# A change to a kernel

A Trainium2 kernel in raw Bass. Each change is traced through the code before it is run; then its result is given, and at the end why.

## The inputs

From the reference program:

~~~python
D_MODEL = 1024
BATCH = 1
SEQ = 1024
DEPTH = 1
DEC_BATCH = 8
DEC_SEQ = 4
PAST_LEN = 8192
PAGE_SIZE = 128
PLE_DIM = 256
GDN_WIDTH = D_MODEL // 2
GDN_HEAD_DIM = 128
GDN_HEADS = GDN_WIDTH // GDN_HEAD_DIM
GDN_QKV_DIM = 3 * GDN_WIDTH
GDN_CONV = 4
GDN_CHUNK = 64
SC_WIDTH = D_MODEL - GDN_WIDTH
SC_CONV = 3
D_FF = 4 * D_MODEL
EPS = 1e-6
OFF_QKV = 0
OFF_A = OFF_QKV + GDN_QKV_DIM
OFF_B = OFF_A + GDN_HEADS
OFF_Z = OFF_B + GDN_HEADS
OFF_SC_B = OFF_Z + GDN_WIDTH
OFF_SC_C = OFF_SC_B + SC_WIDTH
OFF_SC_H = OFF_SC_C + SC_WIDTH
IN_DIM = OFF_SC_H + SC_WIDTH
kernel_name = "hymba_gdn_shortconv_decode_step"
_drawn_inputs = setup_inputs
def setup_inputs(seed: int = 0) -> dict:
    key = jax.random.key(seed)
    ks = jax.random.split(key, 24)
    f32 = jnp.float32
    nrm = lambda k_, shape, scale: jax.random.normal(k_, shape, f32) * scale
    gain = lambda k_, shape: 1.0 + 0.02 * jax.random.normal(k_, shape, f32)
    a_init = jax.random.uniform(ks[10], (DEPTH, GDN_HEADS), f32, 1.0, 16.0)
    dt = jnp.exp(jax.random.uniform(ks[11], (DEPTH, GDN_HEADS), f32, np.log(1e-3), np.log(1e-1)))
    return {
        "x_prompt": nrm(ks[0], (BATCH, SEQ, D_MODEL), 1.0),
        "x_sample": nrm(ks[1], (DEC_BATCH, DEC_SEQ, D_MODEL), 1.0),
        "state_gdn_conv": nrm(ks[2], (DEPTH, DEC_BATCH, GDN_CONV - 1, GDN_QKV_DIM), 1.0),
        "state_gdn": nrm(ks[3], (DEPTH, DEC_BATCH, GDN_HEADS, GDN_HEAD_DIM, GDN_HEAD_DIM), 0.3),
        "state_sc_conv": nrm(ks[4], (DEPTH, DEC_BATCH, SC_CONV - 1, SC_WIDTH), 1.0),
        "p_prompt": nrm(ks[5], (DEPTH, BATCH, SEQ, PLE_DIM), 1.0),
        "p_sample": nrm(ks[6], (DEPTH, DEC_BATCH, DEC_SEQ, PLE_DIM), 1.0),
        "norm_mix": gain(ks[7], (DEPTH, D_MODEL)),
        "w_in": nrm(ks[8], (DEPTH, D_MODEL, IN_DIM), D_MODEL ** -0.5),
        "w_conv_qkv": nrm(ks[9], (DEPTH, GDN_CONV, GDN_QKV_DIM), GDN_CONV ** -0.5),
        "a_log": jnp.log(a_init),
        "dt_bias": dt + jnp.log(-jnp.expm1(-dt)),
        "w_gdn_norm": gain(ks[12], (DEPTH, GDN_HEAD_DIM)),
        "w_conv_sc": nrm(ks[13], (DEPTH, SC_CONV, SC_WIDTH), SC_CONV ** -0.5),
        "w_out": nrm(ks[14], (DEPTH, D_MODEL, D_MODEL), D_MODEL ** -0.5),
        "norm_mlp": gain(ks[15], (DEPTH, D_MODEL)),
        "w_up": nrm(ks[16], (DEPTH, D_MODEL, D_FF), D_MODEL ** -0.5),
        "w_down": nrm(ks[17], (DEPTH, D_FF, D_MODEL), D_FF ** -0.5),
        "norm_ple": gain(ks[18], (DEPTH, D_MODEL)),
        "w_ple_gate": nrm(ks[19], (DEPTH, D_MODEL, D_MODEL), D_MODEL ** -0.5),
        "w_ple_proj": nrm(ks[20], (DEPTH, PLE_DIM, D_MODEL), PLE_DIM ** -0.5),
        "norm_f": gain(ks[21], (D_MODEL,)),
    }
def setup_inputs(seed=0):
    import zlib
    import numpy as np
    out = dict(_drawn_inputs(seed))
    spreads = {}
    factors = {'w_gdn_norm': 8.0, 'norm_mlp': 3.749, 'norm_ple': 8.0, 'norm_f': 2.747}
    for name, (base, spread) in spreads.items():
        noise = np.random.default_rng([zlib.crc32(name.encode()), seed]).standard_normal(out[name].shape)
        drawn = base * np.exp(spread * noise) if base else spread * noise
        out[name] = jnp.asarray(drawn.astype(out[name].dtype))
    for name, factor in factors.items():
        out[name] = (out[name] * factor).astype(out[name].dtype)
    return out
~~~

## The kernel

This version passes the check below. Parts that the changes do not touch are left out, as marked.

~~~python
import concourse.bass as bass
from concourse import mybir
from contextlib import ExitStack
P = 128
D = 1024
KD = D // P
TP = 1024
NB = 8
NT = 4
TS = NB * NT
T = TP + TS
TH = T // 3
NTT = TP // P
H = 4
GW = H * P
QKV = 3 * GW
NQ = QKV // P
SCW = D - GW
NSC = SCW // P
CW = 4
SW = 3
PAD = CW - 1
SEG = PAD + NT
PRE = PAD + TP + NB * SEG
CV = PRE - PAD
FF = 4 * D
FC = 4
NFC = FF // P // FC
PLE = 256
KP = PLE // P
EPS = 1e-6
OFF_A = QKV
OFF_Z = OFF_A + 2 * H
OFF_SB = OFF_Z + GW
OFF_SC = OFF_SB + SCW
OFF_SH = OFF_SC + SCW
QSCALE = float(P) ** -0.5
LEVELS = 7
SQUARE = 5
NPAR = NTT + 1
STEPS = (["begin0", "prep_norm0", "prep_kk0", "prep_norm1", "prep_kk1", "prep_x0", "prep_x1"]
         + [f"{w}{x}_{l}" for l in range(1, LEVELS) for w, x in (("y", 0), ("y", 1), ("z", 0), ("z", 1))]
         + [f"{s}{x}" for x in range(2) for s in ("s_in", "s_solve", "s_out", "s_norm")])
BODY_MM = 4 * KD * 9
FILL = {"begin0": 50, "prep_norm0": 38, "prep_norm1": 38, "prep_kk0": 16, "prep_kk1": 21, "prep_x0": 4, "prep_x1": 2,
# ... lines 46 to 50 left out
def fill_range(step):
    at = sum(FILL[s] for s in STEPS[:STEPS.index(step)])
    return at, at + FILL[step]
def thirds_after(step):
    a, b = fill_range(step)
    return [t for t in range(12) if a < 24 * (t + 1) <= b]
class Signals:
    def __init__(self, sem):
# ... lines 59 to 124 left out
        self.at_made = sem("at_made")
        self.x_updated = sem("x_updated")
        self.ktok_made = sem("ktok_made")
        self.r_vec = sem("r_vec")
# ... lines 129 to 183 left out
def trunk(nc, x_p, x_s, st_qkv, st_gdn, st_sc, p_p, p_s, norm_mix, w_in, w_cq, a_log, dt_bias, w_gn, w_cs,
# ... lines 185 to 187 left out
    ALU, ACT = mybir.AluOpType, mybir.ActivationFunctionType
    MUL, ADD, SUB, MAX, MIN = ALU.mult, ALU.add, ALU.subtract, ALU.max, ALU.min
    ds = bass.ds
    z_dram = nc.dram_tensor("z_spill", (H, P, T), f32, kind="Internal").ap()
    y_dram = nc.dram_tensor("ysc_spill", (NSC * P, T), f32, kind="Internal").ap()
# ... lines 193 to 199 left out
    with ctx:
        def sb(name, shape, dt=f32, scope=ctx):
            return scope.enter_context(nc.sbuf_tensor(name, shape, dt))
        def sem(name):
            return ctx.enter_context(nc.semaphore(name))
# ... lines 205 to 251 left out
        S = sb("S", [P, H, P], scope=mixer)
        Tb = [sb(f"Tb{i}", [P, H, P], scope=mixer) for i in range(5)]
        kn = [sb(f"kn{x}", [P, H, P], scope=mixer) for x in range(2)]
        AT = [sb(f"AT{x}", [P, H, P], scope=mixer) for x in range(2)]
        PT = [sb(f"PT{x}", [P, H, P], scope=mixer) for x in range(2)]
        qg = [sb(f"qg{x}", [P, H, P], scope=mixer) for x in range(2)]
        X = [sb(f"X{x}", [P, H, P], scope=mixer) for x in range(2)]
        XT = [sb(f"XT{x}", [P, H, P], scope=mixer) for x in range(2)]
# ... lines 260 to 285 left out
        pg = [ctx.enter_context(nc.psum_tensor(f"pg{i}", [P, 512], f32)) for i in range(3)]
        bk = [ctx.enter_context(nc.psum_tensor(f"bk{i}", [P, 512], f32)) for i in range(5)]
# ... lines 288 to 291 left out
        sm = Signals(sem)
        def at(base, p=0, step=1):
            return base if isinstance(p, int) and p == 0 else p * step + base
        def twelfths(b, p, q):
            return at(12 * b + q, p, 24)
        def cols(n):
            return slice(n * TH, (n + 1) * TH)
        def tokens(t):
            return P if t < NTT else TS
        def heads(ap):
            return ap.rearrange("p (h t) -> p h t", h=H)
        def spread(ap, n):
            return ap[:, :, None].to_broadcast([ap.shape[0], ap.shape[1], n])
        def samples(ap):
            return ap[:, PAD + TP:PRE].rearrange("p (b s) -> p b s", s=SEG)
        def sample_cv(ap):
            return samples(ap)[:, :, 0:NT]
        def flat(ap):
            return ap[:, :, :].rearrange("p h t -> p (h t)")
        SMALL = H * TS
        def hsmall(ap):
            return ap.rearrange("p (h t) -> p h t", h=H)
        U_QKV, U_B, U_OUT = 1, 1 + NQ, 1 + NQ + 16
        U_MLP = U_OUT + KD
        U_PLE = U_MLP + 8 * NFC
        N_UNITS = U_PLE + 10
        def up_unit(c):
            return U_MLP if c == 0 else U_MLP + 4 + 8 * (c - 1)
        def down_unit(c):
            return U_MLP + 8 * (c + 1) if c < NFC - 1 else U_MLP + 8 * NFC - 4
        MLP_ORDER = [("up", 0)]
# ... lines 323 to 326 left out
        LAST_TILES = (range(0, 2), range(2, 5), range(5, NTT + 1))
        def last_product(hf, g):
            return (g // 3, g % 3) if hf == 0 else (g % 4, g // 4)
        WIDE = 2 * P
        CHAIN_ABS, CHAIN_LOG_A, CHAIN_G = 3, 20, 23
        PARAMS = 16 * (6 + CW + SW)
        ZEROED = 5
        STATES_OUT = 16 * (1 + 6 + 2)
        MASKS = 1
# ... lines 336 to 338 left out
            def load_w(b, p, src, kt):
                if b >= 2 or not isinstance(p, int):
                    sp.wait_ge(sm.w_lo_made, at(b - 1, p, 2))
                dst = w_raw[b % 2][:, :, :].rearrange("p (k d) m -> p k (d m)", k=kt)
                sp.dma_start(dst, src).then_inc(raw_in[b % 2], 16)
# ... lines 344 to 354 left out
            def load(dst, src):
                sp.dma_start(dst, src, allow_slow_non_contiguous=True).then_inc(sm.params_in, 16)
# ... lines 357 to 390 left out
            sp.dma_start(XT[1][:, :, TS:2 * TS], y_dram[:, TP:T].rearrange("(h p) t -> p h t", p=P)) \
                .then_inc(sm.zs_loaded, 16)
            for i in range(NSC):
                part = rest if i < NSC - 1 else slice(0, TP)
                sp.dma_start(qkv[:, H + i, part], y_dram[i * P:(i + 1) * P, part]).then_inc(sm.yt_loaded, 16)
            for i in range(H):
                sp.dma_start(qkv[:, 2 * H + i, rest], z_dram[i, :, rest]).then_inc(sm.zt_loaded, 16)
            sp.wait_ge(sm.s_updated, 4 * (NTT + 1))
            sp.dma_start(os_p[0, 0].rearrange("h d e -> d h e"), S[:, :, :]).then_inc(sm.states_out, 16)
            sp.wait_ge(sm.so_copied, 4)
            for i, buf in enumerate((kn[1], AT[1], PT[1])):
                f = slice(i * GW, (i + 1) * GW)
                flat = buf[:, :, :].rearrange("p h t -> p (h t)")
                sp.dma_start(oc_p[0, 0, :, f], flat[0:PAD, :]).then_inc(sm.states_out, 16)
                sp.dma_start(oc_s[0, :, :, f].rearrange("b w f -> (b w) f"),
                             flat[PAD:PAD * (NB + 1), :]).then_inc(sm.states_out, 16)
            flat = qg[1][:, :, :].rearrange("p h t -> p (h t)")
            sp.dma_start(osc_p[0, 0], flat[0:2, :]).then_inc(sm.states_out, 16)
            sp.dma_start(osc_s[0].rearrange("b w f -> (b w) f"), flat[2:2 * (NB + 1), :]) \
                .then_inc(sm.states_out, 16)
            sp.wait_ge(sm.o_made, NTT + 2)
            def load_xcol(x, i):
                f = ds(i * WIDE + x * P, P)
                sp.dma_start(x_col[x][:, 0:NTT, :], x_p[0].rearrange("(t p) d -> p t d", p=P)[:, :, f]) \
                    .then_inc(xcol_in[x], 16)
                sp.dma_start(x_col[x][0:TS, NTT, :], x_s.rearrange("b t d -> (b t) d")[:, f]) \
                    .then_inc(xcol_in[x], 16)
            for x in range(2):
                f = slice(x * P, (x + 1) * P)
                sp.dma_start(x_col[x][:, 0:NTT, :], x_p[0].rearrange("(t p) d -> p t d", p=P)[:, :, f]) \
                    .then_inc(xcol_in[x], 16)
                sp.dma_start(x_col[x][0:TS, NTT, :], x_s.rearrange("b t d -> (b t) d")[:, f]) \
                    .then_inc(xcol_in[x], 16)
            for h in range(H):
                sp.wait_ge(sm.s_out_made, 2 * (h + 1))
                sp.dma_start(os_s[0, :, h, :, :].rearrange("b d e -> d b e"), S_in[:, h, :, :]) \
                    .then_inc(sm.sample_states_out, 16)
            sp.wait_ge(sm.sample_states_out, 16 * H)
            with sp.Fori(1, KD // 2) as i:
                for x in range(2):
                    load_w(U_OUT + x, i, wout_v[:, :, ds(i * WIDE + x * P, P)], KD)
                    sp.wait_ge(sm.xcol_turned, at(x - 1, i, 2))
                    load_xcol(x, i)
            for kind, c in MLP_ORDER:
                if kind == "up":
                    with sp.Fori(0, FC // 2) as i:
                        for x in range(2):
                            load_w(up_unit(c) + x, i, wup_v[:, :, ds(i * WIDE + (c * FC + x) * P, P)], KD)
                else:
                    with sp.Fori(0, 2) as i:
                        for x in range(2):
                            load_w(down_unit(c) + x, i,
                                   wdn_v[:, c * FC:(c + 1) * FC, ds(i * 2 * WIDE + x * WIDE, WIDE)], FC)
            for hf in range(2):
                with sp.Fori(0, 2) as i:
                    for x in range(2):
                        load_w(U_PLE + 5 * hf + x, i,
                               wg_v[:, :, ds(i * WIDE + (4 * hf + x) * P, P)], KD)
                load_w(U_PLE + 5 * hf + 4, 0, wp_v[:, :, hf * 4 * P:(hf + 1) * 4 * P], KP)
                if hf == 0:
                    sp.wait_ge(sm.mm_done, 12 * U_PLE)
                    for t in range(NTT + 1):
                        src = p_p[0, 0, t * P:(t + 1) * P, :] if t < NTT else p_s[0].rearrange("b t d -> (b t) d")
                        sp.dma_start(p_tok[t][0:tokens(t), :], src).then_inc(sm.p_loaded, 16)
            for t in range(NTT + 1):
                sp.wait_ge(sm.y_act, t + 1)
                sp.wait_ge(sm.y_dve, t + 1)
                dst = y_p[0, t * P:(t + 1) * P, :] if t < NTT else y_s.rearrange("b t d -> (b t) d")
                sp.dma_start(dst, y_tok[t % 3][0:tokens(t), :]).then_inc(y_sent[t % 3], 16)
            for i in range(3):
                sp.wait_ge(y_sent[i], 16 * 3)
        @block.tensor
        def _(pe):
            mm, turn = nc.tensor.matmul, nc.tensor.transpose
            def group(b, p, q, s, bank, terms):
                if 12 * b + q - 2 * s > 0:
                    pe.wait_ge(sm.evacuated, twelfths(b, p, q - 2 * s))
                for i, (w, a) in enumerate(terms):
                    last = mm(pg[bank][:, 0:TH], w, a, start=i == 0, stop=i == len(terms) - 1)
                last.then_inc(sm.mm_done, s)
            def panel_ready(b, p):
                pe.wait_ge(sm.w_lo_made, at(b + 1, p, 2))
            def parts(slot, kt, d, hi, lo, n):
                wh = w_hi[slot][:, :, :].rearrange("p (k d) m -> p k d m", k=kt)
                wl = w_lo[slot][:, :, :].rearrange("p (k d) m -> p k d m", k=kt)
                out = []
                for k in range(kt):
                    out += [(wh[:, k, d, :], hi[:, k, cols(n)]), (wh[:, k, d, :], lo[:, k, cols(n)]),
                            (wl[:, k, d, :], hi[:, k, cols(n)])]
                return out
            def unit(b, p, kt, hi, lo, ready=None, banks_out=None, then=None):
                panel_ready(b, p)
                per = KD // kt
                for d in range(per):
                    for n in range(3):
                        if ready is not None and d == 0:
                            pe.wait_ge(*ready(n))
                        if banks_out is not None and d == 0:
                            pe.wait_ge(sm.evacuated, banks_out[n])
                        s = 4 // per
                        group(b, p, (3 * d + n) * s, s, n, parts(b % 2, kt, d, hi, lo, n))
                        if then is not None and d == 0 and n == 1:
                            then()
            pe.wait_ge(sm.consts_made, 3)
            for t in range(NTT + 1):
                n = tokens(t)
                pe.wait_ge(x_loaded[t], 16)
                for hf in range(2):
                    i = 2 * t + hf
                    if i >= 4:
                        pe.wait_ge(sm.xw_made, i - 3)
                    for k in range(4):
                        f = slice((4 * hf + k) * P, (4 * hf + k + 1) * P)
                        last = turn(bk[i % 4][:, k * P:k * P + n], x_tok[t][0:n, f], ident[0:n, 0:n])
                    last.then_inc(sm.x_turned, 1)
                if t in (4, 7):
                    whole = 3 if t == 4 else 6
                    pe.wait_ge(sm.xlo_even, whole)
                    pe.wait_ge(sm.xlo_odd, whole)
                    panel_ready(0, 0)
                    g = (t - 4) // 3
                    group(0, 0, 4 * g, 4, g, parts(0, KD, 0, act_hi, act_lo, g))
            pe.wait_ge(sm.states_in, 32)
            for j in range(NQ):
                turn(bk[4][:, j * 24:(j + 1) * 24], st_in[:, j * P:(j + 1) * P], ident[0:24, 0:24])
            for j in range(NSC):
                last = turn(bk[4][:, 288 + j * 16:288 + (j + 1) * 16], sc_in[:, j * P:(j + 1) * P],
                            ident[0:16, 0:16])
            last.then_inc(sm.st_turned, 1)
            pe.wait_ge(sm.xlo_even, NTT + 1)
            pe.wait_ge(sm.xlo_odd, NTT + 1)
            group(0, 0, 8, 4, 2, parts(0, KD, 0, act_hi, act_lo, 2))
            pe.wait_ge(sm.rdiag_made, 3)
            pe.wait_ge(sm.xw_made, 2 * (NTT + 1))
            mm(bk[0][:, :], ones[:, :], Tb[0][:, :, :], start=True, stop=True)
            mm(bk[1][:, :], ones[:, :], Tb[1][:, :, :], start=True, stop=True)
            mm(bk[2][:, 0:TS], ones[0:TS, :], Tb[2][0:TS, 0, 0:TS], start=True, stop=True) \
                .then_inc(sm.r_spread, 1)
            pe.wait_ge(sm.evacuated, 12)
            pe.wait_ge(sm.r_ready, 3)
            for t in range(NTT + 1):
                last = turn(bk[0][0:tokens(t), t * 8:(t + 1) * 8], cv[0][0:8, t * P:t * P + tokens(t)],
                            ident[0:8, 0:8])
            last.then_inc(sm.ab_turned, 1)
            with pe.Fori(0, NQ // 2) as i:
                for x in range(2):
                    unit(U_QKV + x, i, KD, act_hi, act_lo)
            pe.wait_ge(sm.chain, CHAIN_LOG_A)
            pe.wait_ge(sm.masks_made, MASKS)
            mm(bk[0][:, 0:32], m_inc[:, :], log_a[:, 0:NTT, :], start=True, stop=True)
            mm(bk[0][0:TS, 32:36], m_smp[:, :], log_a[0:TS, NTT, :], start=True, stop=True)
            mm(bk[0][0:TS, 36:40], m_blk[:, :], log_a[0:TS, NTT, :], start=True, stop=True) \
                .then_inc(sm.g_summed, 1)
            with pe.Fori(0, NSC) as j:
                def fill(step):
                    a, b = fill_range(step)
                    for i in range(a, b):
                        m, r = divmod(i, KD * 9)
                        n, r = divmod(r, KD * 3)
                        if r == 0:
                            if n == 0:
                                panel_ready(U_B + m, 2 * j)
                            pe.wait_ge(sm.evacuated, twelfths(U_B + m, 2 * j, 4 * n - 8))
                        k, r = divmod(r, 3)
                        slot = (U_B + m) % 2
                        w = (w_hi, w_hi, w_lo)[r][slot][:, k, :]
                        last = mm(pg[n][:, 0:TH], w, (act_hi, act_lo, act_hi)[r][:, k, cols(n)],
                                  start=k == 0 and r == 0, stop=k == KD - 1 and r == 2)
                        if k == KD - 1 and r == 2:
                            last.then_inc(sm.mm_done, 4)
                def per_head(f):
                    for h in range(H):
                        last = f(h, slice(h * P, (h + 1) * P))
                    return last
                fill("begin0")
                for x in range(2):
                    c1 = 2 * j + x + 1
                    pe.wait_ge(sm.squared, 2 * c1)
                    if x == 0:
                        pe.wait_ge(sm.o_made, 2 * j + 1)
                    else:
                        pe.wait_ge(sm.at_made, 2 * j + 1)
                    mm(bk[0][:, :], ones[:, :], Tb[0][:, :, :], start=True, stop=True)
                    mm(bk[1][:, :], ones[:, :], Tb[1][:, :, :], start=True, stop=True)
                    pe.wait_ge(sm.diag_made, c1)
                    mm(bk[2][:, :], ones[:, :], X[x][:, :, :], start=True, stop=True) \
                        .then_inc(sm.norms_summed, 1)
                    fill(f"prep_norm{x}")
                    pe.wait_ge(sm.qk_made, 2 * c1)
                    per_head(lambda h, s: mm(bk[0][:, s], kn[x][:, h, :], kn[x][:, h, :], start=True, stop=True))
                    per_head(lambda h, s: mm(bk[1][:, s], kn[x][:, h, :], Tb[4][:, h, :], start=True, stop=True)) \
                        .then_inc(sm.kk_made, 1)
                    fill(f"prep_kk{x}")
                for x in range(2):
                    fill(f"prep_x{x}")
                for l in range(1, LEVELS):
                    for x in range(2):
                        n1 = at(2 * (l - 1) + x + 1, j, 12)
                        pe.wait_ge(sm.lt_made, n1)
                        pe.wait_ge(sm.x_copied if l == 1 else sm.x_updated,
                                   at(x + 1, j, 2) if l == 1 else at(4 * (l - 2) + 2 * x + 2, j, 22))
                        per_head(lambda h, s: mm(bk[x][:, s], Tb[2 + x][:, h, :], X[x][:, h, :],
                                                 start=True, stop=True)).then_inc(sm.y_mm, 1)
                        fill(f"y{x}_{l}")
                    for x in range(2):
                        zb, ztb = (bk[2], bk[3]) if x == 0 else (bk[4], bk[1])
                        pe.wait_ge(sm.ycopy_made, at(2 * (l - 1) + x + 1, j, 12))
                        if l < LEVELS - 1:
                            last = per_head(lambda h, s: mm(zb[:, s], XT[x][:, h, :], Tb[x][:, h, :],
                                                            start=True, stop=True))
                        if l >= SQUARE:
                            last = per_head(lambda h, s: mm(ztb[:, s], Tb[x][:, h, :], XT[x][:, h, :],
                                                            start=True, stop=True))
                        last.then_inc(sm.z_mm, 1)
                        fill(f"z{x}_{l}")
                for x in range(2):
                    c1 = 2 * j + x + 1
                    pe.wait_ge(sm.v_staged, c1)
                    pe.wait_ge(sm.x_updated, at(21 + x, j, 22))
                    pe.wait_ge(sm.s_updated, at(4 * x + 4, j, 8))
                    per_head(lambda h, s: turn(bk[4][:, s], kn[x][:, h, :], ident[:, :]))
                    per_head(lambda h, s: turn(bk[3][:, s], X[x][:, h, :], ident[:, :]))
                    per_head(lambda h, s: mm(bk[2][:, s], kn[x][:, h, :], S[:, h, :], start=True, stop=True)) \
                        .then_inc(sm.in_mm, 1)
                    fill(f"s_in{x}")
                    pe.wait_ge(sm.r_vec, 4 * c1)
                    if x == 1:
                        pe.wait_ge(sm.o_rs_made, 4 * j + 1)
                    per_head(lambda h, s: mm(bk[0][:, s], XT[x][:, h, :], Tb[0][:, h, :], start=True, stop=True)) \
                        .then_inc(sm.solve_mm, 1)
                    fill(f"s_solve{x}")
                    pe.wait_ge(sm.qg_made, 2 * j + x + 2)
                    pe.wait_ge(sm.vnew_made, c1)
                    pe.wait_ge(sm.ktok_made, c1)
                    pe.wait_ge(sm.o_made, 2 * j + x + 1)
                    def out_head(h, s):
                        mm(bk[1][:, s], S[:, h, :], qg[x][:, h, :], start=True, stop=False)
                        return mm(bk[1][:, s], Tb[1][:, h, :], PT[x][:, h, :], start=False, stop=True)
                    per_head(out_head)
                    per_head(lambda h, s: mm(bk[3][:, s], Tb[2][:, h, :], Tb[1][:, h, :], start=True, stop=True)) \
                        .then_inc(sm.out_mm, 1)
                    fill(f"s_out{x}")
                    pe.wait_ge(sm.o_squared, c1)
                    mm(bk[0][:, :], ones[:, :], Tb[4][:, :, :], start=True, stop=True).then_inc(sm.onorm_mm, 1)
                    fill(f"s_norm{x}")
            small = slice(0, H * TS)
            def hs(h):
                return slice(h * TS, (h + 1) * TS)
            T4 = [b[:, :, :].rearrange("p h t -> p (h t)") for b in Tb]
            knf, ATf, PTf, XTf, Xf = [b[0][:, :, :].rearrange("p h t -> p (h t)") for b in (kn, AT, PT, XT, X)]
            pe.wait_ge(sm.q_act, 2)
            pe.wait_ge(sm.q_dve, 1)
            pe.wait_ge(sm.o_made, NTT + 1)
            mm(bk[0][:, small], ones[:, :], T4[0][:, small], start=True, stop=True)
            mm(bk[1][:, small], ones[:, :], T4[1][:, small], start=True, stop=True)
            mm(bk[2][:, small], ones[0:TS, :], Xf[0:TS, small], start=True, stop=True).then_inc(sm.q_pe, 1)
            pe.wait_ge(sm.q_dve, 3)
            pe.wait_ge(sm.q_act, 6)
            for h in range(H):
                mm(bk[0][0:TS, hs(h)], knf[:, hs(h)], knf[:, hs(h)], start=True, stop=True)
            for h in range(H):
                mm(bk[1][0:TS, hs(h)], knf[:, hs(h)], T4[4][:, hs(h)], start=True, stop=True)
            for h in range(H):
                last = turn(bk[3][0:TS, h * P:(h + 1) * P], knf[:, hs(h)], ident[:, :])
            last.then_inc(sm.q_pe, 1)
            pe.wait_ge(sm.q_pool, 5)
            for h in range(H):
                last = turn(bk[0][0:TS, 256 + h * TS:256 + (h + 1) * TS], XTf[0:TS, hs(h)], ident[0:TS, 0:TS])
            last.then_inc(sm.q_pe, 1)
            pe.wait_ge(sm.q_dve, 7)
            pe.wait_ge(sm.sin_loaded, 16 * H)
            def against_state(h):
                for b in range(NB):
                    c = (h * NB + b) * 8
                    last = mm(bk[4][:, c:c + 8], S_in[:, h, b, :], T4[0][:, c:c + 8], start=True, stop=True)
                return last
            against_state(0)
            pe.wait_ge(sm.q_act, 9)
            for h in range(H):
                last = mm(bk[1][0:TS, 256 + h * TS:256 + (h + 1) * TS], T4[2][0:TS, hs(h)], Xf[0:TS, hs(h)],
                          start=True, stop=True)
            last.then_inc(sm.q_pe, 1)
            against_state(1)
            pe.wait_ge(sm.q_act, 10)
            for h in range(H):
                last = mm(bk[2][0:TS, hs(h)], T4[3][0:TS, hs(h)], XTf[0:TS, hs(h)], start=True, stop=True)
            last.then_inc(sm.q_pe, 1)
            against_state(2)
            against_state(3).then_inc(sm.q_pe, 1)
            pe.wait_ge(sm.q_dve, 8)
            for h in range(H):
                last = turn(bk[0][0:TS, h * P:(h + 1) * P], T4[1][:, hs(h)], ident[:, :])
            last.then_inc(sm.q_pe, 1)
            pe.wait_ge(sm.mix_lo, H)
            pe.wait_ge(sm.mix_y_lo, NSC)
            panel_ready(U_OUT, 0)
            group(U_OUT, 0, 0, 4, 0, parts(U_OUT % 2, KD, 0, act_hi, act_lo, 0))
            pe.wait_ge(sm.q_dve, 9)
            pe.wait_ge(sm.q_act, 11)
            for h in range(H):
                last = mm(bk[2][0:TS, h * P:(h + 1) * P], XTf[0:TS, hs(h)], T4[3][0:TS, h * P:(h + 1) * P],
                          start=True, stop=True)
            last.then_inc(sm.q_pe, 1)
            pe.wait_ge(sm.q_dve, 10)
            for h in range(H):
                last = mm(bk[1][:, hs(h)], T4[2][0:TS, h * P:(h + 1) * P], PTf[0:TS, hs(h)], start=True, stop=True)
            last.then_inc(sm.q_pe, 1)
            group(U_OUT, 0, 4, 4, 1, parts(U_OUT % 2, KD, 0, act_hi, act_lo, 1))
            pe.wait_ge(sm.q_act, 12)
            mm(bk[0][:, small], ones[:, :], T4[4][:, small], start=True, stop=True).then_inc(sm.onorm_mm, 1)
            def state_product(i):
                pe.wait_ge(sm.q_pool, 6 + i)
                if i >= 4:
                    pe.wait_ge(sm.s_out_made, i - 3)
                mm(bk[i % 4][:, :], T4[0][0:TS, i // 2 * P:(i // 2 + 1) * P], by_seq[i % 4][0:TS, :, :],
                   start=True, stop=True).then_inc(sm.q_pe, 1)
            by_seq = (AT[0], X[0], X[1], Tb[3])
            pe.wait_ge(sm.q_dve, 11)
            pe.wait_ge(sm.q_act, 13)
            for i in range(3):
                state_product(i)
            for i in range(NQ):
                if i % 4 == 0 and i > 0:
                    pe.wait_ge(sm.so_copied, i // 4)
                last = turn(bk[3][0:27, (i % 4) * P:(i % 4 + 1) * P], st_O[:, i, :], ident[:, :])
                if i % 4 == 3:
                    last.then_inc(sm.so_turned, 1)
            pe.wait_ge(sm.so_copied, 3)
            for i in range(NSC):
                last = turn(bk[3][0:18, i * P:(i + 1) * P], sc_O[:, i, :], ident[:, :])
            last.then_inc(sm.so_turned, 1)
            pe.wait_ge(sm.mix_lo, H + 1)
            pe.wait_ge(sm.mix_y_lo, NSC + 1)
            group(U_OUT, 0, 8, 4, 2, parts(U_OUT % 2, KD, 0, act_hi, act_lo, 2))
            pe.wait_ge(sm.so_copied, 4)
            for i in range(3, 2 * H):
                state_product(i)
            pieces = [[(0, 0, 128, 0), (1, 0, 128, 128), (2, 0, 96, 256)],
                      [(2, 96, 128, 0), (3, 0, 128, 32), (4, 0, 128, 160), (5, 0, 64, 288)],
                      [(5, 64, 128, 0), (6, 0, 128, 64), (7, 0, 128, 192), (8, 0, 32, 320)]]
            def out_unit(x, i):
                b = U_OUT + x
                panel_ready(b, i)
                for n in range(3):
                    if not isinstance(i, int) or x > 0:
                        group(b, i, 4 * n, 4, n, parts(b % 2, KD, 0, act_hi, act_lo, n))
                    pe.wait_ge(sm.consts_made, 3)
                    pe.wait_ge(xcol_in[x], at(32, i, 32))
                    for t, a, e, c in pieces[n]:
                        last = turn(bk[n][:, c:c + e - a], x_col[x][a:e, t, :], ident[a:e, a:e])
                    last.then_inc(sm.xcol_turned if n == 2 else sm.xcol_turned3, 1)
            pe.wait_ge(sm.s_out_made, 2 * H)
            for x in range(2):
                out_unit(x, 0)
            with pe.Fori(1, KD // 2) as i:
                for x in range(2):
                    out_unit(x, i)
            def sum_squares():
                for n in range(3):
                    last = mm(bk[n][:, 0:TH], ones[:, :], ssq[:, cols(n)], start=True, stop=True)
                last.then_inc(sm.rms_mm, 1)
            def mlp_sums():
                pe.wait_ge(sm.ssq_added, 2 + 3 * KD)
                pe.wait_ge(sm.evacuated, 12 * U_MLP)
                sum_squares()
            def p_turns():
                pe.wait_ge(sm.p_loaded, 16 * (NTT + 1))
                pe.wait_ge(sm.rms_ready, 6)
                for k in range(KP):
                    for t in range(NTT):
                        turn(bk[2 * k + t // 4][:, (t % 4) * P:(t % 4 + 1) * P],
                             p_tok[t][:, k * P:(k + 1) * P], ident[:, :])
                for k in range(KP):
                    last = turn(bk[4][:, k * TS:(k + 1) * TS], p_tok[NTT][0:TS, k * P:(k + 1) * P],
                                ident[0:TS, 0:TS])
                last.then_inc(sm.p_turned, 1)
            def ple_sums():
                pe.wait_ge(sm.ssq_added, 2 + 6 * KD)
                sum_squares()
            for kind, c in MLP_ORDER:
                u = up_unit(c) if kind == "up" else down_unit(c)
                if kind == "up" and c == 0:
                    for i in range(FC // 2):
                        for x in range(2):
                            unit(u + x, i, KD, act_hi, act_lo, lambda n: (sm.split_lo, KD * (n + 1)),
                                 then=mlp_sums if i == x == 0 else None)
                elif kind == "up":
                    pe.wait_ge(sm.evacuated, 12 * u - 2)
                    with pe.Fori(0, FC // 2) as i:
                        for x in range(2):
                            unit(u + x, i, KD, act_hi, act_lo, lambda n: (sm.split_lo, KD * (n + 1)))
                else:
                    with pe.Fori(0, 2) as i:
                        for x in range(2):
                            unit(u + x, i, FC, u_hi[c % 2], u_lo[c % 2],
                                 lambda n: (sm.u_lo_made, 2 + 3 * FC * (c + 1)))
            for hf in range(2):
                u = U_PLE + 5 * hf
                for i in range(2):
                    for x in range(2):
                        unit(u + x, i, KD, act_hi, act_lo, lambda n: (sm.split_lo, 3 * KD + KD * (n + 1)),
                             banks_out=[12 * u - (2, 1)[hf] * (2 - n) for n in range(3)] if i == x == 0 else None,
                             then={(0, 0, 0): ple_sums, (0, 1, 1): p_turns}.get((hf, i, x)))
                if hf == 0:
                    unit(u + 4, 0, KP, p_hi, p_lo, lambda n: (sm.p_lo_made, 6))
            def last_norm(third):
                pe.wait_ge(sm.ssq_added, 2 + 6 * KD + 12 + 4 * (third + 1))
                if third > 0:
# ... lines 799 to 823 left out
        def _(act):
            def op(out, in_, func, **kw):
                return nc.scalar.activation(out, in_, func, **kw)
            def split_w(b, p):
                if b >= 2:
                    act.wait_ge(sm.mm_done, twelfths(b - 1, p, 0))
                act.wait_ge(raw_in[b % 2], at(16 * (b // 2 + 1), p, 16))
                act.wait_ge(sm.consts_made, 3)
                op(w_hi[b % 2][:, :, :], w_raw[b % 2][:, :, :], ACT.Copy).then_inc(sm.w_hi_made, 1)
            def unit_done(b, p):
                if b + 2 + (2 * p if isinstance(p, int) else 0) < N_UNITS:
                    split_w(b + 2, p)
# ... lines 836 to 892 left out
                def chunk_cols(x):
                    return ds(j * 2 * P + x * P, P)
                def squares(x):
                    op(Tb[0][:, :, :], qkv[:, 0:H, chunk_cols(x)], ACT.Square).then_inc(sm.squared, 1)
                    op(Tb[1][:, :, :], qkv[:, H:2 * H, chunk_cols(x)], ACT.Square).then_inc(sm.squared, 1)
                def norm_root(x):
                    act.wait_ge(sm.o_rs_made, at(2 * x + 1, j, 4))
                    act.wait_ge(sm.consts_made, 3)
                    op(Tb[4][:, :, :], Tb[4][:, :, :], ACT.Exp, scale=-0.5).then_inc(sm.o_rs_made, 1)
# ... lines 902 to 951 left out
            F = [flat(b) for b in Tb]
# ... lines 953 to 996 left out
            def rms(scale_count):
                act.wait_ge(sm.rms_mm, scale_count)
                for n in range(3):
                    op(r_b[:, cols(n)], bk[n][:, 0:TH], ACT.Ln, scale=1.0 / D, bias=eps[:, 0:1]) \
                        .then_inc(sm.rms_log, 1)
                for n in range(3):
                    act.wait_ge(sm.rms_log, 3 * scale_count)
                    op(r_b[:, cols(n)], r_b[:, cols(n)], ACT.Exp, scale=-0.5).then_inc(sm.rms_ready, 1)
            def split_x(gain, n):
                for k in range(KD):
                    op(act_hi[:, k, cols(n)], xres[:, k, cols(n)], ACT.Copy, scale=gain[:, k:k + 1]) \
                        .then_inc(sm.split_hi, 1)
# ... lines 1009 to 1015 left out
                    def residual(n):
                        act.wait_ge(sm.xcol_turned if n == 2 else sm.xcol_turned3,
                                    at(x + 1, i, 2) if n == 2 else at(2 * x + n + 1, i, 4))
                        act.wait_ge(sm.consts_made, 3)
                        op(xres[:, ds(2 * i + x, 1), cols(n)].rearrange("p a t -> p (a t)"), bk[n][:, 0:TH],
                           ACT.Copy).then_inc(sm.xr_copied, 1)
# ... lines 1022 to 1097 left out
            def p_high():
                act.wait_ge(sm.p_turned, 1)
                for k in range(KP):
                    for i in range(2):
                        op(p_hi[:, k, i * 512:(i + 1) * 512], bk[2 * k + i][:, :], ACT.Copy) \
                            .then_inc(sm.p_hi_made, 1)
                for k in range(KP):
                    op(p_hi[:, k, TP:T], bk[4][:, k * TS:(k + 1) * TS], ACT.Copy).then_inc(sm.p_hi_made, 1)
            for hf in range(2):
                u = U_PLE + 5 * hf
                def gates(i):
                    for x in range(2):
                        for n in range(3):
                            act.wait_ge(sm.evacuated, twelfths(u + x, i, 4 * n + 4))
                            act.wait_ge(sm.consts_made, 3)
                            op(gate[:, ds(2 * i + x, 1), cols(n)].rearrange("p a t -> p (a t)"),
                               tm[(3 * x + n) % 2][:, :], ACT.Sigmoid).then_inc(sm.gate_made, 1)
                            if (hf, i, x, n) == (0, 1, 1, 1):
                                p_high()
                        unit_done(u + x, i)
# ... lines 1118 to 1134 left out
        def _(dve):
            tt, ts_, stt = nc.vector.tensor_tensor, nc.vector.tensor_scalar, nc.vector.scalar_tensor_tensor
            def split_w(b, p):
                dve.wait_ge(sm.w_hi_made, at(b + 1, p, 2))
                tt(w_lo[b % 2][:, :, :], w_raw[b % 2][:, :, :], w_hi[b % 2][:, :, :].bitcast(f32), SUB) \
                    .then_inc(sm.w_lo_made, 1)
            def unit_done(b, p):
                if b + 2 + (2 * p if isinstance(p, int) else 0) < N_UNITS:
                    split_w(b + 2, p)
            def product_ready(b, p, q):
                dve.wait_ge(sm.mm_done, twelfths(b, p, q))
            steps = [0]
            def link(ins):
                steps[0] += 1
                ins.then_inc(sm.chain, 1)
                dve.wait_ge(sm.chain, steps[0])
# ... lines 1151 to 1201 left out
            def to_columns(buf, n, b, p, inc):
                a = n * TH
                e = min(a + TH, TP)
                last = tt(buf[:, PAD + a:PAD + e], pg[n][:, 0:e - a], r_b[:, a:e], MUL)
                if n == 2:
                    last = tt(samples(buf)[:, :, PAD:SEG], pg[n][:, e - a:TH].rearrange("p (b t) -> p b t", t=NT),
                              r_b[:, TP:T].rearrange("p (b t) -> p b t", t=NT), MUL)
                last.then_inc(sm.evacuated, inc)
# ... lines 1210 to 1220 left out
                    def tap(w):
                        return cq_w[:, j, w:w + 1].rearrange("p a w -> p (a w)")
# ... lines 1223 to 1233 left out
            def chunk(ap, c):
                return ap[:, c, :].rearrange("p a h -> p (a h)")
# ... lines 1236 to 1262 left out
            with dve.Fori(0, NSC) as j:
                def diagonal(x):
                    tt(X[x][:, :, :], ident[:, None, :].to_broadcast([P, H, P]),
                       spread(chunk(g_tok, ds(2 * j + x, 1)), P), MUL).then_inc(sm.diag_made, 1)
                def normed_output(x):
                    dve.wait_ge(sm.o_rs_made, at(2 * x + 2, j, 4))
                    tt(qkv[:, 0:H, ds(j * 2 * P + x * P, P)], heads(bk[1]), Tb[4][:, :, :], MUL) \
                        .then_inc(sm.o_made, 1)
                diagonal(0)
                for step in STEPS:
# ... lines 1273 to 1301 left out
                    elif step[0] == "z":
# ... lines 1303 to 1307 left out
                        if l > 1:
                            dve.wait_ge(sm.x_updated, at(4 * (l - 2) + 2 * x + 2, j, 22))
                        if l < LEVELS - 1:
                            tt(X[x][:, :, :], X[x][:, :, :], heads(zb), SUB).then_inc(sm.x_updated, 1)
                        if l < SQUARE:
                            dve.wait_ge(sm.x_updated, at(4 * (l - 1) + 2 * x + 1, j, 22))
                            nc.vector.transpose(flat(XT[x]), flat(X[x])).then_inc(sm.x_updated, 1)
                        else:
                            tt(XT[x][:, :, :], XT[x][:, :, :], heads(ztb), SUB).then_inc(sm.x_updated, 1)
                    elif step.startswith("s_in"):
                        dve.wait_ge(sm.in_mm, c1)
# ... lines 1319 to 1338 left out
            F = [flat(b) for b in Tb]
# ... lines 1340 to 1359 left out
            def by_sequence(ap):
                return ap.rearrange("p (hb t) -> p hb t", t=NT)
# ... lines 1362 to 1402 left out
            def split_x(gain, n, count):
                for k in range(KD):
                    dve.wait_ge(sm.split_hi, count + KD * n + k + 1)
                    stt(act_lo[:, k, cols(n)], xres[:, k, cols(n)], gain[:, k:k + 1],
                        act_hi[:, k, cols(n)].bitcast(f32), MUL, SUB).then_inc(sm.split_lo, 1)
            def rows(ap):
                return ap.rearrange("p a t -> p (a t)")
            def out_pair(i):
                for x in range(2):
                    b = U_OUT + x
                    for n in range(3):
                        product_ready(b, i, 4 * n + 4)
                        dve.wait_ge(sm.xr_copied, at(3 * x + n + 1, i, 6))
                        x_t = rows(xres[:, ds(2 * i + x, 1), cols(n)])
                        tt(x_t, x_t, pg[n][:, 0:TH], ADD).then_inc(sm.evacuated, 4)
                        if isinstance(i, int) and x == 1:
                            split_x(n_mlp, n, 0)
                    unit_done(b, i)
# ... lines 1421 to 1444 left out
                    def down_pair(i):
                        for x in range(2):
                            for g in range(6):
                                product_ready(u + x, i, 2 * g + 2)
                                x_t = rows(xres[:, ds(4 * i + 2 * x + g // 3, 1), cols(g % 3)])
                                tt(x_t, x_t, pg[g % 3][:, 0:TH], ADD).then_inc(sm.evacuated, 2)
                                if c == NFC - 1 and i == x == 1 and g >= 3:
                                    split_x(n_ple, g - 3, 3 * KD)
                            unit_done(u + x, i)
# ... lines 1454 to 1472 left out
            def p_low():
                for k in range(KP):
                    for i in range(2):
                        dve.wait_ge(sm.p_hi_made, 2 * k + i + 1)
                        tt(p_lo[:, k, i * 512:(i + 1) * 512], bk[2 * k + i][:, :],
                           p_hi[:, k, i * 512:(i + 1) * 512].bitcast(f32), SUB).then_inc(sm.p_lo_made, 1)
                for k in range(KP):
                    dve.wait_ge(sm.p_hi_made, 3 * KP)
                    tt(p_lo[:, k, TP:T], bk[4][:, k * TS:(k + 1) * TS], p_hi[:, k, TP:T].bitcast(f32), SUB) \
                        .then_inc(sm.p_lo_made, 1)
            for hf in range(2):
                u = U_PLE + 5 * hf
                def gates(i):
                    for x in range(2):
                        for n in range(3):
                            g = 3 * x + n
                            if hf == 0:
                                dve.wait_ge(sm.rms_ready, 3 + n + 1)
                            product_ready(u + x, i, 4 * n + 4)
                            dve.wait_ge(sm.gate_made, at(12 * hf + g + 1, i, 6))
                            tt(tm[g % 2][:, :], pg[n][:, 0:TH], r_b[:, cols(n)], MUL).then_inc(sm.evacuated, 4)
                            if (hf, i, x, n) == (0, 1, 1, 1):
                                p_low()
                        unit_done(u + x, i)
# ... lines 1497 to 1546 left out
            def keep(ap, base, pattern, mult):
                pool.wait_ge(sm.made, made[0])
                nc.gpsimd.affine_select(out=ap, in_=ap, compare_op=ALU.is_ge, fill=0.0, base=base,
                                        pattern=pattern, channel_multiplier=mult).then_inc(sm.made, 1)
                made[0] += 1
# ... lines 1552 to 1568 left out
            def sequences(ap, n):
                return ap.rearrange("p a (b w) -> p (a b) w", w=n)
# ... lines 1571 to 1629 left out
            def all_heads(m):
                return m[:, None, :].to_broadcast([P, H, P])
# ... lines 1632 to 1636 left out
                    def level(l):
                        tt(Tb[2 + x][:, :, :], AT[x][:, :, :], all_heads(m_lev[l]), MUL).then_inc(sm.lt_made, 1)
# ... lines 1639 to 1667 left out
            def small(ap):
                return hsmall(ap[0:TS, 0:SMALL])
            def small_mask(m):
                return m[0:TS, None, 0:TS].to_broadcast([TS, H, TS])
# ... lines 1672 to 1694 left out
            def zero_sums():
                nc.gpsimd.memset(ssq[:, :], 0.0).then_inc(sm.ssq_zeroed, 1)
            def add_squares(g, base, i=0, step=0, third=None):
                n = g % 3 if third is None else third
                pool.wait_ge(sm.sq_made, at(base + g + 1, i, step))
                tt(ssq[:, cols(n)], ssq[:, cols(n)], sq[g % 2][:, :], ADD).then_inc(sm.ssq_added, 1)
# ... lines 1701 to 1716 left out
def kernel(**inputs):
# ... lines 1718 to 1727 left out
    for name in names:
# ... lines 1729 to 1732 left out
        args.append(nc.dram_tensor(f"in_{name}", a.shape, mybir.dt.float32, kind="ExternalInput").ap())
    for i, shape in enumerate(outs):
        args.append(nc.dram_tensor(f"out_{i}", shape, mybir.dt.float32, kind="ExternalOutput").ap())
# ... lines 1736 to 1739 left out
~~~

## The check

Each version is built for the chip and then run in the instruction-level simulator with its race detector on. The run must end, and the outputs must be finite and agree with the reference within bounds. A version can fail by a data race, a semaphore race, a deadlock, NaN or inf, wrong values, a read of memory that it has not written, or a refusal by the build. The simulator fills memory that was never written with NaN and refuses most reads of bytes that still belong to an earlier tile.

## Change 1, to the kernel above

~~~diff
--- before.py
+++ after.py
@@ -588,13 +588,16 @@
                         n1 = at(2 * (l - 1) + x + 1, j, 12)
                         pe.wait_ge(sm.lt_made, n1)
                         pe.wait_ge(sm.x_copied if l == 1 else sm.x_updated,
-                                   at(x + 1, j, 2) if l == 1 else at(4 * (l - 2) + 2 * x + 2, j, 22))
+                                   at(x + 1, j, 2) if l == 1 else
+                                   at(4 * (l - 2) + 2 * x + (2 if l > SQUARE else 1), j, 22))
                         per_head(lambda h, s: mm(bk[x][:, s], Tb[2 + x][:, h, :], X[x][:, h, :],
                                                  start=True, stop=True)).then_inc(sm.y_mm, 1)
                         fill(f"y{x}_{l}")
                     for x in range(2):
                         zb, ztb = (bk[2], bk[3]) if x == 0 else (bk[4], bk[1])
                         pe.wait_ge(sm.ycopy_made, at(2 * (l - 1) + x + 1, j, 12))
+                        if l > 1:
+                            pe.wait_ge(sm.x_updated, at(4 * (l - 2) + 2 * x + 2, j, 22))
                         if l < LEVELS - 1:
                             last = per_head(lambda h, s: mm(zb[:, s], XT[x][:, h, :], Tb[x][:, h, :],
                                                             start=True, stop=True))
~~~

### Trace

1. Hunk by hunk.
   - Hunk A changes the PE wait before the y product of levels 2 to 6. The base on `sm.x_updated` becomes `4*(l-2)+2*x+1` for l = 2..5 and stays `+2` for l = 6. It stands before the read of X[x] and the writes of banks bk[0]/bk[1].
   - Hunk B adds, before the z products for l > 1, `pe.wait_ge(sm.x_updated, at(4*(l-2)+2*x+2, j, 22))`. It guards XT[x] and banks zb and ztb.

2. Meaning of the counts, from the DVE "z" branch.
   - For l = 1..4, each x does the X update (+1), waits, and transposes into XT (+1). That is 4 per level, 16 in all.
   - For l = 5, each x does X (+1) and XT (+1), giving 20.
   - For l = 6 there is only XT, giving 22, which matches the stride.
   - After level l-1, X[x] is new at 4(l-2)+2x+1 and XT[x] at 4(l-2)+2x+2.

3. Hunk A, operands. The y product is `mm(bk[x][:, s], Tb[2 + x][:, h, :], X[x][:, h, :], ...)`. It reads X and not XT.
   - j=0, l=2: x=0 waits 1 (X[0] of level 1), x=1 waits 3 (X[1] of level 1).
   - j=1, l=4, x=1: 22+8+2+1 = 33. The increments are 22 from j=0, 8 from levels 1 and 2, 2 from x=0 of level 3, then X[1] of level 3. Correct.
   - j=3, l=6: 66+18 and 66+20, unchanged.
   - Tb[2+x] is still covered by `lt_made`.

4. Hunk A, banks. Could the y product write a bank that DVE still reads?
   - bk[0] is never a z bank; its reader is the y copy, and PE waited for `ycopy_made` of level l-1 before that level's z products.
   - bk[1] is `ztb` for x=1, written only `if l >= SQUARE`, so at levels 5 and 6. The y product that meets a pending DVE read of it is l=6, x=1, where level 5's `XT[1] - ztb` makes count 20. `2 if l > SQUARE else 1` gives 16+2+2 = 20 there.
   - At l=5 the preceding level 4 takes the transpose branch, reads SBUF only, and leaves bk[1] alone. The threshold sits on the right level, so no PSUM collision arises.

5. Does the transpose clash with the earlier y product? `nc.vector.transpose(flat(XT[x]), flat(X[x]))` reads X[x], which the y product also reads, and writes XT[x], which it does not touch. These two reads of SBUF, one by PE and one by DVE, need no order.

6. Hunk B, the moved protection. `mm(zb[:, s], XT[x][:, h, :], Tb[x][:, h, :])` needs XT[x] of level l-1.
   - l=2, x=0 waits 2, x=1 waits 4. l=5: 14 and 16. l=6: 18 and 20, already met.
   - l=1 has no new wait and needs none that the diff removed: its `x_copied` wait in the y block is unchanged.
   - zb: DVE's read of zb at level l-1 is the X update, one count earlier, so it is covered. ztb for x=0, bk[3], is written at l=5 and again at l=6 after count 18, which is level 5's read of it.

7. Writes that follow the earlier y product. X[x] of level l is rewritten only after that level's z products give zb; these follow the y products in PE order, and matmuls complete in program order. The DVE update also waits `x_updated` at 4(l-2)+2x+2, so the previous transpose has finished reading X[x]. The wait lines on `z_mm` and the y copy are left out; the diff does not change them. `y_mm` may now come before the transpose ends. Its visible purpose is Tb[x] and Tb[2+x], neither touched by the transpose.

8. Semaphore meaning. Can another increment meet the odd value? `x_updated` is incremented in the printed lines only by DVE. The transpose at level l-1 already waits `at(4*(l-1)+2*x+1, j, 22)`, in its own level number; with l-1 put in, that is PE's new value, for levels 1..4. So the next increment cannot run before X's. For x=1 the value 4(l-2)+3 contains x=0's transpose, and VectorE is a strict FIFO per the Trainium skill's PSUM page. The meaning is single.

9. Deadlock. The z wait needs level l-1's transpose, which depends only on DVE's X update and products of level l-1, all issued by PE earlier. It needs no z or y product of level l. The fills in between use pg banks and `evacuated`, and their order is unchanged. No cycle appears.

10. Forecast: a pass. The change splits one wait into X readiness and XT readiness. The riskiest new access is the y product at l=6, x=1 into bk[1], closed by `2 if l > SQUARE`; next comes the z product's read of XT, closed by the added wait. What remains uncertain is only an unseen consumer of `y_mm` that relies on XT being complete.

Verdict before the run: it passes the check (chance of passing: 93 in 100).

### Result

The version passed the check. It also gave the right result on a Trainium2 chip.

## Why change 1 passed

A near version failed with a data race:

~~~text
PsumBankConflict: PSUM bank conflict (core 0): PE WRITE(bk1) and the earlier DVE READ(bk1) both use PSUM bank 4, partitions 0-31, and nothing orders them: the earlier instruction is DVE instruction #225 and engine PE is only synchronized with DVE instructions through #224.
Prior Instruction I-9492 : DVE TensorTensor out=[dt.float32@XT1_set:[[512, 128], [1, 512]]] in=[dt.float32@XT1_set:[[512, 128], [1, 512]], dt.float32@bk1_set:[[512, 128], [1, 512]]] op=AluOpType.subtract  update:S[x_updated]++1
[cut]
~~~

From that version to this one:

~~~diff
--- before.py
+++ after.py
@@ -589,5 +589,6 @@
                         pe.wait_ge(sm.lt_made, n1)
                         pe.wait_ge(sm.x_copied if l == 1 else sm.x_updated,
-                                   at(x + 1, j, 2) if l == 1 else at(4 * (l - 2) + 2 * x + 1, j, 22))
+                                   at(x + 1, j, 2) if l == 1 else
+                                   at(4 * (l - 2) + 2 * x + (2 if l > SQUARE else 1), j, 22))
                         per_head(lambda h, s: mm(bk[x][:, s], Tb[2 + x][:, h, :], X[x][:, h, :],
                                                  start=True, stop=True)).then_inc(sm.y_mm, 1)
~~~

The y product writes `bk[x]` and reads `X[x]`, so at most levels the X increment is enough. It could break most easily at l=6, x=1. Level 5 satisfies `if l >= SQUARE`, so its z product for x=1 put `ztb` in `bk[1]`, and DVE reads it in `tt(XT[x][:, :, :], XT[x][:, :, :], heads(ztb), SUB)`. That subtract makes `x_updated` 20 (j=0); X[1]'s update makes it 19. The term `(2 if l > SQUARE else 1)` gives 16+2+2 = 20, so PE waits for the read. At l=2..5 the preceding level transposes in SBUF, and no DVE read of `bk[1]` is pending there.

The near version used `+ 1` everywhere, hence 19 at this point. Its message names the pair's DVE side, I-9492, which subtracts `bk1` from `XT1` and increments `x_updated`, against a PE write to `bk1`; PE is synchronized only through #224, one instruction short of #225. That the PE write is the l=6, x=1 y product is likely; only its bank is named.

The rule is the PSUM page's: two engines must not touch one bank and quadrant at once; the message reports that nothing orders two such accesses. XT readiness for the z products is kept by the added `pe.wait_ge(sm.x_updated, at(4 * (l - 2) + 2 * x + 2, j, 22))`. No run of this change without that wait is shown.

The trace in hindsight. The forecast was right. Step 4 decided it: it found the level 5 read of `bk[1]` that makes count 20 and checked that the threshold starts at l=6, the place where the near version failed. Recounted: 16+4+2 = 22 per trip; 22+8+2+1 = 33; at l=6, 18 and 20; the z waits at l=5, 14 and 16. Steps 4 and 7 lean on left-out lines for the y copy and its waits, which step 7 says are left out. The pass settles step 10's doubt about an unseen user of `y_mm` needing a finished XT, as far as the simulator's race detector sees; the chip run gave the right result.

To carry over. When a wait on a shared counter is lowered to the count of the operand read, check at each loop level whether the dropped increment also marked another engine's last read of the PSUM bank about to be written, especially where a branch such as `l >= SQUARE` changes what that increment stands for.
